# A change to a kernel

A Trainium2 kernel in Tile. Each change is traced through the code before it is run; then its result is given, and at the end why.

## The inputs

From the reference program:

~~~python
D_MODEL = 1024
BATCH = 1
SEQ = 1024
DEPTH = 2
GRID_W = 64
CTX_LEN = 256
HD = 64
D_A = D_MODEL // 2
D_B = D_MODEL - D_A
H_A = D_A // (2 * HD)
H_B = D_B // HD
QBLK = 128
WIN_R = 8
WIN_C = 16
ROPE_THETA = 10000.0
D_RNN = D_MODEL
N_RG_BLOCKS = 8
RG_BW = D_RNN // N_RG_BLOCKS
RG_C = 8.0
CONV_RNN = 4
D_FF = ((8 * D_MODEL // 3 + 127) // 128) * 128
CONV_FFN = 3
N_EVEN = (DEPTH + 1) // 2
N_ODD = DEPTH // 2
DEEPNORM_ALPHA = (2 * DEPTH) ** 0.25
DEEPNORM_BETA = (8 * DEPTH) ** -0.25
NORM_EPS = 1e-5
kernel_name = 'hybrid_diffattn_natten_rglru_dit'
_drawn_inputs = setup_inputs
def setup_inputs(seed: int = 0) -> dict:
    key = jax.random.key(seed)
    keys = list(jax.random.split(key, 40))
    f32 = jnp.float32
    def nrm(shape, scale):
        return jax.random.normal(keys.pop(), shape, f32) * scale
    u = jax.random.uniform(keys.pop(), (N_ODD, 2, D_RNN), f32, 0.81, 0.998)
    s = u ** (1.0 / RG_C)
    beta = DEEPNORM_BETA
    return {
        'x': nrm((BATCH, SEQ, D_MODEL), 1.0),
        'c': nrm((BATCH, D_MODEL), 1.0),
        'ctx': nrm((BATCH, CTX_LEN, D_MODEL), 1.0),
        'c_ctx': nrm((D_MODEL,), 1.0),
        'ada_w': nrm((DEPTH, D_MODEL, 6 * D_MODEL), 0.5 * D_MODEL ** -0.5),
        'ada_b': nrm((DEPTH, 6 * D_MODEL), 0.01),
        'ln1_g': 1.0 + nrm((DEPTH, D_MODEL), 0.02),
        'ln1_b': nrm((DEPTH, D_MODEL), 0.02),
        'ln2_g': 1.0 + nrm((DEPTH, D_MODEL), 0.02),
        'ln2_b': nrm((DEPTH, D_MODEL), 0.02),
        'ffn_w_up': nrm((DEPTH, D_MODEL, 2 * D_FF), D_MODEL ** -0.5),
        'ffn_conv_w': nrm((DEPTH, CONV_FFN, 2 * D_FF), CONV_FFN ** -0.5),
        'ffn_conv_b': nrm((DEPTH, 2 * D_FF), 0.01),
        'ffn_w_down': nrm((DEPTH, D_FF, D_MODEL), beta * D_FF ** -0.5),
        'att_w_in': nrm((N_EVEN, D_MODEL, 3 * (D_A + D_B)), D_MODEL ** -0.5),
        'att_w_out': nrm((N_EVEN, D_A + D_B, D_MODEL), beta * (D_A + D_B) ** -0.5),
        'diff_lq1': nrm((N_EVEN, HD), 0.1),
        'diff_lk1': nrm((N_EVEN, HD), 0.1),
        'diff_lq2': nrm((N_EVEN, HD), 0.1),
        'diff_lk2': nrm((N_EVEN, HD), 0.1),
        'diff_subln_g': 1.0 + nrm((N_EVEN, 2 * HD), 0.02),
        'na_rpb': nrm((N_EVEN, H_B, 2 * WIN_R - 1, 2 * WIN_C - 1), 0.02),
        'rnn_w_in': nrm((N_ODD, D_MODEL, 2 * D_RNN), D_MODEL ** -0.5),
        'rnn_conv_w': nrm((N_ODD, CONV_RNN, D_RNN), CONV_RNN ** -0.5),
        'rnn_conv_b': nrm((N_ODD, D_RNN), 0.01),
        'rg_a_param': jnp.log(s) - jnp.log1p(-s),
        'rg_wa': nrm((N_ODD, 2, N_RG_BLOCKS, RG_BW, RG_BW), RG_BW ** -0.5),
        'rg_ba': nrm((N_ODD, 2, N_RG_BLOCKS, RG_BW), 0.01),
        'rg_wx': nrm((N_ODD, 2, N_RG_BLOCKS, RG_BW, RG_BW), RG_BW ** -0.5),
        'rg_bx': nrm((N_ODD, 2, N_RG_BLOCKS, RG_BW), 0.01),
        'rnn_w_out': nrm((N_ODD, D_RNN, D_MODEL), beta * D_RNN ** -0.5),
    }
def setup_inputs(seed=0):
    import zlib
    import numpy as np
    out = dict(_drawn_inputs(seed))
    spreads = {}
    factors = {'ctx': 3.754,
     'ada_b': 5.01,
     'ffn_conv_b': 34.593,
     'diff_lq1': 8.0,
     'diff_lk1': 8.0,
     'diff_lq2': 8.0,
     'diff_lk2': 8.0,
     'diff_subln_g': 52.436,
     'na_rpb': 64.0,
     'rnn_conv_b': 8.0,
     'rg_ba': 64.0,
     'rg_bx': 64.0}
    for name, (base, spread) in spreads.items():
        noise = np.random.default_rng([zlib.crc32(name.encode()), seed]).standard_normal(out[name].shape)
        drawn = base * np.exp(spread * noise) if base else spread * noise
        out[name] = jnp.asarray(drawn.astype(out[name].dtype))
    for name, factor in factors.items():
        out[name] = (out[name] * factor).astype(out[name].dtype)
    return out
~~~

## The kernel

This version passes the check below. Parts that the changes do not touch are left out, as marked.

~~~python
import itertools
from contextlib import ExitStack
import numpy as np
import concourse.bass as bass
import concourse.tile as tile
from concourse import mybir
F32 = mybir.dt.float32
F32R = mybir.dt.float32r
AF = mybir.ActivationFunctionType
ALU = mybir.AluOpType
AX = mybir.AxisListType
PSUM = bass.MemoryType.PSUM
DRAM = bass.MemoryType.DRAM
P = 128
D = 1024
KD = D // P
TL = 1024
TC = 256
T = TL + TC
NT = T // P
NTL = TL // P
# ... lines 22 to 27 stand in the diff
NEG = -1e30
CHUNKS = ((0, 512), (512, 512), (1024, 256))
LCHUNKS = CHUNKS[:2]
KEEP = 2
KEEP_LAST = 3
FINISH = "VVVVMMDD"
C_LN = 0
C_FC = C_LN + 64
C_RC = C_FC + 352
C_RG = C_RC + 40
C_END = C_RG + 48
class Kernel:
    def __init__(self, nc, tc, es, a):
        self.nc, self.tc, self.a, self.es = nc, tc, a, es
        self.turns = {}
        self.pe_key = self.ld_key = None
        self.rooms = 0
        self.cast = None
        self.ahead = {}
        self.const = self.pool(es, "const", 1)
        self.ring = self.pool(es, "ring", 3)
        self.aring = None
        d = es.enter_context(tc.tile_pool(name="dram", bufs=1, space=DRAM))
        self.qk_s = [d.tile([2, P, T], F32, name=f"qk_s{i}", tag=f"qk_s{i}") for i in range(16)]
# ... lines 52 to 57 stand in the diff
    def pool(self, es, name, bufs, space=bass.MemoryType.SB, **kw):
        return es.enter_context(self.tc.tile_pool(name=name, bufs=bufs, space=space,
                                                  reuse_waits="tile", **kw))
    def ld(self, out, in_):
        i = self.nc.sync.dma_start(out=out, in_=in_)
        if self.ld_key:
            self.in_turn(self.ld_key, i)
    def st(self, out, in_):
        return self.nc.sync.dma_start(out=out, in_=in_)
    def in_turn(self, key, first, last=None):
        if key in self.turns:
            self.after(first, self.turns[key])
        self.turns[key] = last or first
# ... lines 71 to 73 left out
    def split(self, raw, h, l, sub=None):
        self.cast = self.nc.scalar.copy(h, raw)
        (sub or self.nc.vector).tensor_sub(l, raw, h.bitcast(F32))
    def load_split(self, pool, src, shape, tag, rbufs, bufs, sub=None, cast=None):
        raw = pool.tile(shape, F32, name=tag + "r", tag=tag + "r", bufs=rbufs)
# ... lines 79 to 87 left out
    def weight(self, src, shape=(P, KD, P), sub=None, cast=None):
        return self.load_split(self.ring, src, list(shape), "w", 3, 6, sub or self.nc.gpsimd, cast)
    def mm3(self, out, a, b, first=True, last=True, **kw):
        mm = self.nc.tensor.matmul
        i = mm(out, a[0], b[0], start=first, stop=False, **kw)
        mm(out, a[0], b[1], start=False, stop=False, **kw)
        j = mm(out, a[1], b[0], start=False, stop=last, **kw)
        if self.pe_key:
            self.in_turn(self.pe_key, i, j)
# ... lines 97 to 135 left out
    def fold(self, i, l_ln, ln, l_mod, sh, sc, n=2):
# ... lines 137 to 140 left out
        A, B = self.modA[i][:, :, :n], self.modB[i][:, :, :n]
# ... lines 142 to 144 left out
    def ada(self, pool, jobs, b):
        nc = self.nc
        nr = max(2 if l == 0 or part < 2 else 1 for l, part in jobs)
        rows = pool.tile([P, nr, D], F32, name="c_rows")
        self.ld(rows, self.a["c_rows"][:nr].unsqueeze(0).to_broadcast([P, nr, D]))
        nc.scalar.activation(rows, rows, AF.Silu)
        bias = pool.tile([P, 2, 6, KD], F32, name="ada_b")
        self.ld(bias, self.a["ada_b"])
        for l, part in jobs:
            n = 2 if l == 0 or part < 2 else 1
            assert n <= nr
            sums = pool.tile([P, KD, 2], F32, name="sums", tag="sums", bufs=2)
            for k in range(KD):
                w = self.ring.tile([P, D], F32, name="wr", tag="wr")
                self.ld(w, self.a["ada_w"][l, part, k])
                for s in range(n):
                    out = w if s == n - 1 else self.banks(b, w=D)
                    nc.vector.scalar_tensor_tensor(out, w, 1.0, rows[:, s], op0=ALU.mult, op1=ALU.mult,
                                                   accum_out=sums[:, k, s:s + 1])
                if k < KD - 1:
                    yield
            nc.vector.scalar_tensor_tensor(
                self.modc[l][:, part, :, :n], sums[:, :, :n], 1.0 if part in (1, 4) else 0.0,
                bias[:, l, part].unsqueeze(2).to_broadcast([P, KD, n]), op0=ALU.add, op1=ALU.add)
            if part in (2, 5):
                row = (pool.tile([KD, 2, P], F32, name="row", tag="row") if n == 2 else
                       self.ln.tile([P, 512], F32, name="m", tag="m", bufs=2)[:KD, :2 * P].rearrange(
                           "k (s c) -> k s c", s=2))
                ps = self.bank()[:KD, :n * P]
                for s in range(n):
                    nc.tensor.transpose(ps[:, s * P:(s + 1) * P], self.modc[l][:, part, :, s], self.ident)
                nc.scalar.copy(row[:, :n], ps.rearrange("k (s c) -> k s c", s=n))
                self.st(self.gate_s[l, part // 3, :, :n], row[:, :n])
            yield
    def rows_to_channels(self, pool, ps, bias, dsts):
        nc = self.nc
        rows = pool.tile([5, 512], F32, name="ada_rows", tag="ada_rows", bufs=2)
# ... lines 182 to 199 left out
        self.hl = pool.tile([P, KD, T], F32R, name="hl")
    def alloc_q(self, es, ctx):
        pool = self.pool(es, "hq", 1, side="right")
        two = lambda name, w=(KD // 2, 512): tuple(pool.tile([P, *w], F32R, name=name + i) for i in "hl")
# ... lines 204 to 206 left out
        tiles = [self.room4.tile([P, 2, 512], F32R, name="b12", tag=f"b12{k}") for k in range(KD // 2)]
        self.q["b12"] = tuple([t[:, i] for t in tiles] for i in range(2))
        raw = None if ctx else self.pool(es, "raw", 1, side="right")
        self.raw = None if ctx else [raw.tile([P, 2, 512], F32, name="raw", tag=f"raw{k}")
                                     for k in range(KD // 2)]
    def modulate_q(self, ys, t0, fold):
        nc = self.nc
        half, s = t0 // 4, int(t0 >= NTL)
        n, c0 = len(ys) * P, t0 % 4 * P
        A, B = self.modA[fold], self.modB[fold]
        for k in range(KD):
# ... lines 218 to 220 left out
            m = (self.raw[k][:, half, c0:c0 + n] if self.raw and k < KD // 2 else
                 self.ln.tile([P, 512], F32, name="m", tag="m", bufs=2)[:, :n])
# ... lines 223 to 231 left out
    def sums(self, es):
        K = range(KD // 2)
        add, sub = self.nc.vector.tensor_add, self.nc.vector.tensor_sub
        pool = self.pool(es, "hq1", 1)
        tiles = {(n, k): pool.tile([P, 2, 512], F32R, name=n, tag=f"{n}{k}")
# ... lines 237 to 246 left out
        def minus(n1, n2, k):
# ... lines 248 to 254 left out
            else:
                plus(t, h, n2, k, sub, sub)
            add(t, t, l)
            return t
        for k in K:
            self.split(minus("b12", "b11", k), *self.part("t1", k))
            yield
        for k in K:
            t, t2 = minus("b22", "b12", k), tmp()
            if self.raw:
                add(t2, t, self.raw[k][:, 0])
            else:
                plus(t2, t, "b11", k, add, add)
            self.split(t2, *self.part("t2", k))
            self.split(t, *self.part("t3", k))
            yield
        for k in K:
            t = minus("b21", "t2", k)
            tiles["t4", k] = self.room4.tile([P, 2, 512], F32R, name="t4", tag=f"b12{k}")
            self.split(t, tiles["t4", k][:, 0], tiles["t4", k][:, 1])
            if k == K[-1]:
# ... lines 276 to 281 stand in the diff
            self.mm3(out, (w[0][:, k], w[1][:, k]),
                     (self.hh[:, k, c0:c0 + cn], self.hl[:, k, c0:c0 + cn]), k == 0, k == KD - 1)
            next(more, None)
    def qkv(self, esa):
        nc, a = self.nc, self.a
        with ExitStack() as es:
            pool = self.pool(es, "qkv", 1)
            hh, hl, m = self.hh, self.hl, self.modc[0]
            self.spare((7,))
            with ExitStack() as es1:
                vp = self.pool(es1, "vproj", 1)
                wv = []
                def w_v(half, k):
                    raw = self.ring.tile([P, 512], F32, name="wvr", tag="wr")
# ... lines 296 to 302 stand in the diff
                    for k in ks:
                        self.mm3(ps, (hh[:, k, sl], hl[:, k, sl]), wv[8 * half + k], k == 0,
                                 k == KD - 1)
                    if k == KD - 1:
                        v = vp.tile([P, 512], F32, name="v", tag="v", bufs=2)
                        nc.scalar.copy(v, ps)
                        self.st(self.v_s[t, :, half * 512:half * 512 + 512], v)
                self.ld_key, self.pe_key = "start", "start_pe"
                for q in range(4):
                    rows = self.banks(7)
                    for c in range(4):
                        raw = self.sets[0].tile([P, 2, 512], F32, name="ada_raw",
                                                tag=("kh0", "kh1", "kl0", "kl1", "v")[(4 * q + c) % 5])
                        w = [self.ring.tile([P, 2, 512], F32R, name="w" + i, tag="wq", bufs=6)
                             for i in "hl"]
                        self.ld(raw, a["ada0"][q, :, 2 * c:2 * c + 2])
                        n = 2 if q == 0 and c in (0, 3) else 1
                        for i in range(n):
                            sl = slice(i * 2 // n, (i + 1) * 2 // n)
                            self.split(raw[:, sl], w[0][:, sl], w[1][:, sl],
# ... lines 323 to 332 left out
                    if q:
                        for t in range(3, 7):
                            v_part(0, t, self.banks(t), (2 * q - 1,))
                    for k in (2 * q, 2 * q + 1):
                        xr = self.sets[0].tile([P, T], F32, name="x_raw",
                                               tag=("qr", "kr", "qs0", "qs1")[k % 4])
                        self.ld(xr, a["xT"][:, k])
                        for t0, tn in CHUNKS if k % 2 == 0 else ((0, TL), (TL, TC)):
                            t1, s = t0 + tn, int(t0 >= TL)
                            nc.vector.tensor_scalar(xr[:, t0:t1], xr[:, t0:t1], m[:, 1, k, s:s + 1],
                                                    m[:, 0, k, s:s + 1], op0=ALU.mult, op1=ALU.add)
                            if k % 2 == 0:
                                self.split(xr[:, t0:t1], hh[:, k, t0:t1], hl[:, k, t0:t1])
                        if k % 2:
                            self.split(xr, hh[:, k], hl[:, k])
                        w_v(0, k)
                    for t in range(7):
                        v_part(0, t, self.banks(t), (2 * q,))
                for t in range(7):
# ... lines 352 to 365 stand in the diff
                cos = qp.tile([P, TL], F32, name="cos")
                sin = qp.tile([P, TL], F32, name="sin")
                cyc = itertools.cycle((4, 6, 7))
                self.spare((5,))
                self.ld(cos, a["cos"])
                self.ld(sin, a["sin"])
                shuf = [(i + 16) % 32 for i in range(32)]
                for n, i in enumerate((0, 4, 1, 5, 2, 6, 3, 7, 8, 12, 9, 13, 10, 14, 11, 15)):
                    w = self.weight(a["w_qk"][i], sub=nc.vector)
# ... lines 375 to 377 left out
                    if n == 15:
                        cyc = itertools.cycle((6, 7))
                        self.pe_key = "att_pe"
                        self.first = self.diff.unit(0, 0)
                        for _ in range(4):
                            next(self.first)
                    q = qp.tile([P, T], F32, name="q", tag="q", bufs=2)
# ... lines 385 to 405 left out
    def heads(self, n, out):
# ... lines 407 to 411 left out
        for m in range(2):
            rows = slice(m * 64, m * 64 + 64)
# ... lines 414 to 505 left out
        raw = self.ring.tile([P, D], F32, name="wr", tag="wr", bufs=3)
# ... lines 507 to 512 left out
        st = self.pool_a.tile([P, T], F32, name="st", tag="st", bufs=1)
# ... lines 514 to 523 left out
    def gates(self, pool, l, which, n):
        out = []
        for s in range(n):
            g = pool.tile([P, D], F32, name=f"g{s}")
            src = self.gate_s[l, which, :, s].unsqueeze(0)
            self.ld(g.rearrange("p (k c) -> p k c", k=KD), src.to_broadcast([P, KD, P]))
            out.append(g)
        return out
    def ln_vecs(self, pool, l, which, name="lnv"):
        out = []
        for i in range(2):
            t_ = pool.tile([P, D], F32, name=f"{name}{i}")
            self.bcast_row(t_, self.a["lnv"][l * 4 + which * 2 + i:l * 4 + which * 2 + i + 1])
            out.append(t_)
        return out
    def ln_tile(self, pool, y, x, last):
        nc = self.nc
        s4 = pool.tile([P, 4], F32, name="s4", tag="s4", bufs=4)
        sm, nm, sq, rs = (s4[:, i:i + 1] for i in range(4))
        nc.vector.scalar_tensor_tensor(y, x, ALPHA, y, op0=ALU.mult, op1=ALU.add, accum_out=sm)
        nc.vector.tensor_scalar_mul(nm, sm, -1.0 / D)
        nc.scalar.activation(x, y, AF.Square, bias=nm, accum_out=sq)
        nc.gpsimd.tensor_scalar(rs, sq, 1.0 / D, EPS, op0=ALU.mult, op1=ALU.add)
        nc.gpsimd.tensor_tensor(rs, rs, self.mhalf, op=ALU.pow)
        if not last:
            nc.vector.tensor_mul(nm, nm, rs)
            nc.scalar.activation(y, y, AF.Identity, scale=rs, bias=nm)
        return nm, rs
    def modulate(self, ys, t0, fold):
        nc = self.nc
        s = 0 if t0 < NTL else 1
        n = len(ys) * P
        A, B = self.modA[fold], self.modB[fold]
        sl = slice(t0 * P, t0 * P + n)
        for k in range(KD):
            pt = self.bank()
            for i, y in enumerate(ys):
                nc.tensor.transpose(pt[:, i * P:(i + 1) * P], y[:, k * P:(k + 1) * P], self.ident)
            m = self.ln.tile([P, 512], F32, name="m", tag="m", bufs=2)
            nc.scalar.activation(m[:, :n], pt[:, :n], AF.Identity, scale=A[:, k, s:s + 1],
                                 bias=B[:, k, s:s + 1])
            nc.vector.tensor_copy(self.hh[:, k, sl], m[:, :n])
            nc.vector.tensor_sub(self.hl[:, k, sl], m[:, :n], self.hh[:, k, sl].bitcast(F32))
            yield
    def spare(self, which):
        which = itertools.cycle(which)
        self.bank = lambda: self.banks(next(which))
    def banks(self, i, n=1, w=None):
        return self.pb[:, i * 512:i * 512 + (w or n * 512)]
    def proj_ln(self, src, w, nk, l, which, nt, x_in, x_out, nx, fold, sizes, more=(), held={},
                begun=None, early=False, quarters=False, norm_in=None):
        nc = self.nc
        left = []
# ... lines 577 to 586 stand in the diff
                if norm_in is not None:
                    nc.vector.tensor_mul(x, x, gi[0])
                    nc.vector.tensor_add(x, x, gi[1])
            for size in sizes:
                group, units = units[:size], units[size:]
                full = [t for t, half in group if half == 1]
                wanted = iter(full)
                t0, t1 = group[0][0], group[-1][0] + 1
                n = (t1 - t0) * P
                acc = [self.banks(i) for i in range(size)]
                self.spare(range(min(size, 7), 8))
                steps = 0
                ready = []
                before = self.chain(left)
                self.pe_key = "pj_first" if which == 0 and (l == 0 or t0 == 0) else None
                for k in range(nk):
                    if k == nk - 1:
                        for _ in more:
                            pass
# ... lines 606 to 613 stand in the diff
                    first = early and t0 == 0
                    if tail and t0 == 0:
                        ah, al = self.hh[:, k, :512], self.hl[:, k, :512]
                    else:
                        hl = (self.sets[0].tile([P, T], F32R, name="a", tag=("qs0", "kh0", "kl0")[k % 3])
                              if first else
                              self.aring.tile([P, T], F32R, name="a", tag=f"a{next(self.aslot)}"))
                        ah, al = hl[:, 0:512], hl[:, 512:1024]
                    if t0 == 0 and k in held:
                        ar = held[k]
                    else:
                        ar = (self.sets[0].tile([P, 512], F32, name="ar", tag=("qr", "kr", "v")[k % 3])
                              if first else
                              self.aring.tile([P, 512], F32, name="ar", tag="ar", bufs=3))
                        self.ld(ar[:, :n], src[k, :, t0 * P:t1 * P])
                    self.split(ar[:, :n], ah[:, :n], al[:, :n])
                    ready.append((k, ah, al, wh, wl))
# ... lines 631 to 637 stand in the diff
                        work = [(u, r) for u in range(size) for r in ready]
                        self.pe_key = f"pj{l}{which}"
                    ready = []
                    for u, (kk, ah, al, wh, wl) in work:
                        if steps % 2 and steps > 1:
                            next(more, None)
                        t, half = group[u]
                        ts = slice((t - t0) * P, (t - t0 + 1) * P)
                        hs = slice(half * 512, half * 512 + 512)
                        self.mm3(acc[u], (ah[:, ts], al[:, ts]), (wh[:, hs], wl[:, hs]),
                                 kk == 0, kk == nk - 1)
                        steps += 1
                        if steps >= 8 and steps % 4 == 0:
                            next(before, None)
                self.pe_key = None
                for _ in before:
                    pass
                if begun and t0 == 0:
# ... lines 656 to 694 stand in the diff
                        ys[t] = self.ln.tile([P, T], F32, name="y", tag=f"y{t % 5}")[:, :D]
                    nc.vector.tensor_mul(ys[t][:, hs], o, gt[t >= NTL][:, hs])
                    if half == 1 and not units:
                        norm(t)
                if units:
                    for t in full:
# ... lines 701 to 718 stand in the diff
                yield
            left.pop(0)
    def conv(self, c, u, cvw):
        nc, n = self.nc, u.shape[-1]
        nc.scalar.activation(c, u, AF.Identity, scale=cvw[:, 1:2], bias=cvw[:, 3:4])
        nc.vector.scalar_tensor_tensor(c[:, 1:], u[:, :n - 1], cvw[:, 0:1], c[:, 1:],
                                       op0=ALU.mult, op1=ALU.add)
        nc.vector.scalar_tensor_tensor(c[:, :n - 1], u[:, 1:], cvw[:, 2:3], c[:, :n - 1],
                                       op0=ALU.mult, op1=ALU.add)
    def quarters(self, j, l, order):
        nc, half = self.nc, KD // 2
        have = {}
        def load(part):
            r = self.ring.tile([P, KD, P], F32, name="wr", tag="wr")
            self.ld(r, self.a["w_up"][l, part * KF + j])
            have[f"a{part + 1}1"], have[f"a{part + 1}2"] = r[:, :half], r[:, half:]
# ... lines 735 to 737 left out
        yield
        def parts(x, sub):
            i = next(self.wslot)
            w = (self.ring.tile([P, 2, half, P], F32R, name="wq", tag="wq", bufs=6) if i < 6 else
                 self.aring.tile([P, T], F32R, name="aq", tag=f"a{i - 6}")[:, :D].rearrange(
# ... lines 743 to 745 left out
        def tmp():
            return self.aring.tile([P, 512], F32, name="sq", tag="ar", bufs=3).rearrange(
# ... lines 748 to 766 left out
    def ffn_up(self, l, nt, left, plain, lanes, jobs=()):
        nc, a = self.nc, self.a
        ctx, n = nt > NTL, nt * P
        left = self.chain(left)
        half = KD // 2
# ... lines 772 to 781 left out
        ends = lambda j: "v1" if j < plain else "cv" if ctx else "p4"
        wants = lambda i: (("a11", "a12") if i in ("cg", "g0", "g1") else ("a21", "a22")
                           if i in ("cv", "v0", "v1") else self.SEVEN[i][:1])
        with ExitStack() as es:
# ... lines 786 to 801 left out
            def lane(i):
                return self.ln.tile([P, T], F32, name="lane", tag=f"y{lanes[i]}")
            def copy(ps):
                t_ = self.ln.tile([P, 512], F32, name="m", tag="m", bufs=2)
                nc.scalar.copy(t_, ps)
                return t_
# ... lines 808 to 820 left out
            def bank(j, i):
                A, B, C = (3 * (j % 2) + b for b in range(3))
# ... lines 823 to 833 left out
            def finish(at, j, i):
                A, B, C = (self.banks(3 * (j % 2) + b) for b in range(3))
# ... lines 836 to 863 left out
                elif i == "p6":
                    small[j, 2] = copy(A)
                    if j == plain:
                        t_ = small.pop((j, 2))
                        nc.vector.tensor_add(t_, B, t_)
                        nc.vector.tensor_add(u[j, 0][:, 512:TL], C, t_)
                        gate(j)
                elif i == "p5":
                    small[j, 5] = copy(B if j == plain else C)
                elif i == "p7":
                    u[j, 1] = lane(2)
                    nc.vector.tensor_add(u[j, 1][:, 512:TL], A, small.pop((j, 5)))
                elif i == "p3":
                    if j > plain:
                        nc.vector.tensor_add(u[j, 0][:, 512:TL], C, small.pop((j, 2)))
                        gate(j)
                elif i == "p4":
                    nc.scalar.copy(u[j, 1][:, :512], A)
                    value(j)
                elif i == "cv" and j >= plain:
                    self.conv(c[j, 1][:, TL:], X[:, TC:], chan(j, 1))
                if i == ends(j):
                    g = u.pop((j, 0))
                    nc.vector.tensor_mul(g[:, :n], c.pop((j, 0))[:, :n], c.pop((j, 1))[:, :n])
# ... lines 888 to 894 stand in the diff
                w = made[j]
                self.pe_key = "up" if at < 4 else None
                if at == 4:
                    for _ in left:
                        pass
                    sums = self.sums(es)
                if i in ("g0", "v0", "g1", "v1"):
                    work = [(w[wn], self.part("b" + bn, k), k) for wn, bn in zip(
                        wants(i), ("11", "21") if i[1] == "0" else ("12", "22")) for k in range(half)]
                elif i in ("cg", "cv"):
                    work = [(w[wants(i)[k // half]], [x[:, k] for x in self.hc], k % half)
                            for k in range(KD)]
                else:
                    wn, hn = self.SEVEN[i]
                    if hn == "t4":
                        for _ in sums:
                            pass
                    work = [(w[wn], self.part(hn, k), k) for k in range(half)]
                begins = i[0] != "p" or i in ("p1", "p2", "p5") or j == plain and i == "p3"
                for at_k, (p, h, k) in enumerate(work):
                    self.mm3(bank(j, i), (p[:, 0, k], p[:, 1, k]), h, at_k == 0 and begins,
                             at_k == len(work) - 1, skip_group_check=True)
                    if at < 4 and 8 * at + at_k >= 12:
                        next(left, None)
                finish(at, j, i)
                if at >= 4 and i not in ("cg", "cv") and (at >= begin or made_sums < 2 * half):
                    next(sums, None)
# ... lines 922 to 931 stand in the diff
        es = ExitStack()
        pool = self.pool(es, "rnn", 1)
        ap = self.cv[:, C_RG:C_RG + 16]
        t16 = lambda n: pool.tile([P, 16], F32, name=n)
        z, e, s, q, ac, cf, pcf = (t16(n) for n in ("z", "e", "s", "q", "ac", "cf", "pcf"))
        nc.vector.tensor_scalar_mul(z, ap, -1.0)
        nc.vector.tensor_tensor(e, z, ap, op=ALU.min)
        nc.scalar.activation(e, e, AF.Exp)
# ... lines 940 to 949 left out
        nc.vector.scalar_tensor_tensor(z, ac, 2.0, z, op0=ALU.mult, op1=ALU.add)
# ... lines 951 to 953 left out
        px, py, pg = self.banks(0, w=T), self.banks(3, w=TL), self.banks(5, w=T)
# ... lines 955 to 957 left out
        def lane(i, n):
            j = {0: 0, 1: 1, 4: 2}.get(i)
            if j is None and n % 2:
                return big(f"lane{i}")
            if n % 2:
                return self.aring.tile([P, T], F32, name="lane", tag=f"a{j}")
            return self.ln.tile([P, T], F32, name="lane", tag=f"y{i}")
# ... lines 965 to 970 left out
        def gates(n, g, xs, x, yg):
# ... lines 972 to 1023 left out
        more = iter(())
        held = {}
        self.pe_key = "rnn_pe"
        for n in range(KD):
# ... lines 1028 to 1046 left out
            for t0, t1 in spans:
                for tap, sh in ((0, -2), (1, -1), (3, 1)):
                    lo, hi = max(t0, t0 - sh), min(t1, t1 - sh)
# ... lines 1050 to 1060 left out
            raw = self.aring.tile([P, 512], F32, name="ar", tag="ar", bufs=3)
# ... lines 1062 to 1064 left out
            more = gates(n, g, (xh, xl), x, gelu(n) if n == KD - 1 else None)
        self.pe_key = None
# ... lines 1067 to 1070 left out
    def run(self):
        a = self.a
        self.setup()
        esa = ExitStack()
        self.pb = self.pool(esa, "banks", 1, PSUM).tile([P, 8 * 512], F32, name="pb")
        es0 = ExitStack()
        self.sets = [self.pool(es0, "set0", 1, side="right")]
        with ExitStack() as es:
            with ExitStack() as es1:
                self.alloc_h(es1)
                self.qkv(es)
            self.sets.append(self.pool(es, "set1", 1))
            self.attention()
        self.aring = self.pool(esa, "aring", 1)
        self.aslot = itertools.cycle(range(3))
        self.wslot = itertools.cycle(range(9))
        self.ln = self.pool(esa, "ln", 1)
        esh = ExitStack()
        def begun():
            es0.close()
            self.alloc_q(esh, True)
        left = self.proj_ln(self.att_s, a["w_ao"], KD, 0, 0, NT, a["x"], self.x_s[0], NT, 0, (5, 5, 5, 5),
                            begun=begun, early=True, quarters=True)
        self.ffn_up(0, NT, left, 3, (0, 1, 2, 3, 4), [(1, p) for p in range(2, 6)])
        esh.close()
        self.fold(1, 0, 2, 1, 0, 1)
# ... lines 1097 to 1104 stand in the diff
            self.alloc_q(esh, False)
        left = self.proj_ln(self.r_s, a["w_ro"], KD, 1, 0, NTL, self.x_s[1], self.x_s[2], NTL, 2,
# ... lines 1107 to 1114 stand in the diff
        self.kn = kn
        self.heads, self.outs = [], {}
        for _ in kn.heads(0, self.heads):
            pass
        self.next = iter(())
    def ahead(self, h, b):
        kn = self.kn
        if b == 1:
            self.next = kn.heads(h + 1, self.heads)
            next(self.next)
        elif 1 < b < NTL:
            next(self.next, None)
    def unit(self, h, b):
        kn, nc = self.kn, self.kn.nc
        parts, v = self.heads[h]
        nt, n, nk, k0 = (1, T, NT, 0) if b < NTL else (2, TC, 2, NTL)
        small = lambda name, w: kn.pool_p.tile([P, w], F32, name=name, tag=name, bufs=4)
        nm, ss, rr, cf = small("nm", 4), small("ss", 4), small("rr", 4), small("cf", 2)
# ... lines 1133 to 1178 left out
        rs = pool.tile([P, 2], F32, name="rs", tag="rs", bufs=2)
# ... lines 1180 to 1204 left out
        self.slot, self.pair = 0, 4
# ... lines 1206 to 1237 left out
        self.slot = 2 - self.slot
        nu = 4 if j == NTL else 1
        nm, ss, rr = (kn.pool_p.tile([P, 4], F32, name=s, tag=s, bufs=4)[:, :nu] for s in ("nm", "ss", "rr"))
# ... lines 1241 to 1276 left out
        work = ((ba, 0, 4, 0), (bb, 4, 4 if j == NTL else 2, 4 * P if j == NTL else nr * GW))
# ... lines 1278 to 1357 left out
    ln = np.stack([np.stack([f["ln1_g"][l], f["ln1_b"][l], f["ln2_g"][l], f["ln2_b"][l]])
                   for l in range(2)])
# ... lines 1360 to 1373 left out
    up = low[:, :, np.maximum(np.arange(15) - 1, 0)]
# ... lines 1375 to 1407 left out
~~~

## The check

Each version is built for the chip and then run in the instruction-level simulator with its race detector on. The run must end, and the outputs must be finite and agree with the reference within bounds. A version can fail by a data race, a semaphore race, a deadlock, NaN or inf, wrong values, a read of memory that it has not written, or a refusal by the build. The simulator fills memory that was never written with NaN and refuses most reads of bytes that still belong to an earlier tile. Tile gives a tile its slot at its first write; tiles of one tag take their slots in the order in which the code first writes them, while other ready work may be reordered; a deadlock over slots is found when the kernel is built. The race detector takes semaphore waits and drains, with what follows from them, as order. Queue order serves between TensorE's matmuls and transposes, except in the row-tile case below; on another engine it does not order a compute instruction's write after an earlier compute instruction's read, whatever the distance. It also counts as data races, when nothing orders them, two engines on one PSUM bank and 32-partition quadrant, reads included; two matmuls from different row tiles of one tiling mode into one bank and quadrant; and two Pool instructions in which different Q7 cores both read or both write the same 16 partitions, the cores being counted from each operand's start partition. A wait on an engine's compute instruction covers its earlier compute instructions. Most reads of SBUF or PSUM bytes last written under another tensor's name are refused, padding included.

## Change 1, to the kernel above

~~~diff
--- before.py
+++ after.py
@@ -22,6 +22,7 @@
 GW = 64
 DFF = 2816
 KF = DFF // P
+HF = KF // 2
 ALPHA = float(np.float32((2 * 2) ** 0.25))
 EPS = 1e-5
 LAM0 = 0.8 - 0.6
@@ -52,6 +53,8 @@
         self.v_s = d.tile([NT, P, D], F32, name="v_s", tag="v_s")
         self.att_s = d.tile([KD, P, T], F32, name="att_s", tag="att_s")
         self.g_s = d.tile([KF, P, T], F32, name="g_s", tag="g_s")
+        self.tw_s = d.tile([2, HF, 2, P, D], F32, name="tw_s", tag="tw_s")
+        self.sa_s = d.tile([2, HF, 2, P, TL], F32, name="sa_s", tag="sa_s")
         self.x_s = [d.tile([NT, P, D], F32, name=f"x_s{i}", tag=f"x_s{i}") for i in range(3)]
         self.gate_s = d.tile([2, 2, KD, 2, P], F32, name="gate_s", tag="gate_s")
         self.r_s = d.tile([KD, P, TL], F32, name="r_s", tag="r_s")
@@ -276,6 +279,23 @@
                 es_t.close()
                 self.q["t4"] = tuple([tiles["t4", k][:, i] for k in K] for i in range(2))
             yield
+    def down_sums(self, pool, l, n, bufs):
+        sub = self.nc.vector.tensor_sub
+        for k in range(HF):
+            for c in range(0, 512, n):
+                view = lambda ap: ap.rearrange("p (h c) -> p h c", h=2)[:, :, c:c + n]
+                x, y = (pool.tile([P, 2, n], F32, name="tw", tag=f"tw{i}", bufs=bufs) for i in range(2))
+                self.ld(x, view(self.a["w_dn"][l, k]))
+                self.ld(y, view(self.a["w_dn"][l, HF + k]))
+                yield
+                w11, w12, w21, w22 = x[:, 0], x[:, 1], y[:, 0], y[:, 1]
+                sub(w11, w12, w11)
+                sub(w12, w22, w12)
+                sub(w22, w22, w11)
+                sub(w21, w21, w22)
+                self.st(view(self.tw_s[l, k, 0]), x)
+                self.st(view(self.tw_s[l, k, 1]), y)
+                yield
     def block(self, out, w, c0, cn, more=()):
         more = iter(more)
         for k in range(KD):
@@ -296,7 +316,7 @@
                     h = vp.tile([P, 512], F32R, name="wvh", tag=f"wvh{k}")
                     lo = vp.tile([P, 512], F32R, name="wvl", tag=f"wvl{k}")
                     self.ld(raw, a["w_v"][half, k])
-                    self.split(raw, h, lo, nc.gpsimd)
+                    self.split(raw, h, lo, nc.vector if half else nc.gpsimd)
                     wv.append((h, lo))
                 def v_part(half, t, ps, ks):
                     sl = slice(t * P, (t + 1) * P)
@@ -352,14 +372,17 @@
                     v_part(0, t, self.banks(t), (KD - 1,))
                 self.pe_key = None
                 self.setup2(vp)
-                self.ld_key = None
                 cyc = itertools.cycle(range(7))
+                sums = self.down_sums(vp, 0, 512, 2)
                 for t in range(7, NT):
                     v_part(0, t, self.banks(next(cyc)), range(KD))
                 for k in range(KD):
                     w_v(1, k)
                 for t in range(NT):
                     v_part(1, t, self.banks(next(cyc)), range(KD))
+                    for _ in itertools.islice(sums, 3):
+                        pass
+                self.ld_key = None
             with ExitStack() as es1:
                 qp = self.pool(es1, "qkproj", 1)
                 more = self.ada(qp, [(0, p) for p in (2, 3, 4, 5)] + [(1, 0), (1, 1)], 0)
@@ -577,10 +600,9 @@
         with ExitStack() as es:
             tail, more = more, iter(more)
             units = [(t, half) for t in range(nt) for half in range(2)]
-            pool = gt = gb = None
+            pool = gt = None
             es_rows = ExitStack()
             ys, xs = {}, {}
-            keep = KEEP_LAST if fold is None else KEEP
             def fetch(t):
                 x = xs[t] = pool.tile([P, D], F32, name="x", tag="x", bufs=4)
                 self.ld(x, x_in[t])
@@ -606,8 +628,6 @@
                     if gt is None and k == (nk - 1 if tail else 0):
                         pool = self.pool(es_rows, "pj", 1)
                         gt = self.gates(pool, l, which, 1 + (nt > NTL))
-                        if fold is None:
-                            gb = self.ln_vecs(pool, l, which)
                         if norm_in is not None:
                             gi = self.ln_vecs(pool, *norm_in, "in")
                     wh, wl = self.ahead.pop(k, None) or self.weight(w[k], (P, D), nc.vector)
@@ -631,7 +651,7 @@
                     if pool and not first and (k > 3 and k % 3 == 0 if nk > KD else 1 < k < nk - 1):
                         for t in itertools.islice(wanted, 1):
                             fetch(t)
-                    if not units and nk - keep <= k < nk - 1:
+                    if not units and nk - KEEP <= k < nk - 1:
                         continue
                     work = [(u, r) for r in ready for u in range(size)]
                     if len(ready) > 1:
@@ -656,39 +676,8 @@
                     begun()
                 for t in wanted:
                     fetch(t)
-                last = lambda t: fold is None and FINISH[t] in "DM"
-                sums = {}
                 def norm(t):
-                    sums[t] = self.ln_tile(pool, ys[t], xs.pop(t), last(t))
-                def rows(t):
-                    y = ys[t]
-                    if fold is not None:
-                        self.st(x_out[t], y)
-                        return
-                    if last(t):
-                        halves = [slice(i * 512, i * 512 + 512) for i in range(2)]
-                        nm, rs = sums[t]
-                        for hs in halves:
-                            nc.vector.scalar_tensor_tensor(y[:, hs], y[:, hs], nm, gb[0][:, hs],
-                                                           op0=ALU.add, op1=ALU.mult)
-                        if FINISH[t] == "M":
-                            for hs in halves:
-                                nc.scalar.mul(y[:, hs], y[:, hs], rs)
-                                nc.gpsimd.tensor_add(y[:, hs], y[:, hs], gb[1][:, hs])
-                            self.st(x_out[t], y)
-                            return
-                        for hs in halves:
-                            nc.vector.scalar_tensor_tensor(y[:, hs], y[:, hs], rs, gb[1][:, hs],
-                                                           op0=ALU.mult, op1=ALU.add)
-                            self.st(x_out[t][:, hs], y[:, hs])
-                        return
-                    left.append(scaled(t, y))
-                def scaled(t, y):
-                    nc.vector.tensor_mul(y, y, gb[0])
-                    yield
-                    nc.vector.tensor_add(y, y, gb[1])
-                    self.st(x_out[t], y)
-                    yield
+                    self.ln_tile(pool, ys[t], xs.pop(t), False)
                 for (t, half), o in zip(group, acc):
                     hs = slice(half * 512, half * 512 + 512)
                     if half == 0:
@@ -701,18 +690,35 @@
                         norm(t)
                 for t in full:
                     if t < nx:
-                        rows(t)
+                        self.st(x_out[t], ys[t])
                 if quarters:
                     for q in range(3):
                         part = [t for t in full if t // 4 == q]
                         if part:
                             left.append(self.modulate_q([ys[t] for t in part], part[0], fold))
-                elif fold is not None:
+                else:
                     for part in ([t for t in full if t < NTL], [t for t in full if t >= NTL]):
                         if part:
                             left.append(self.modulate([ys[t] for t in part], part[0], fold))
             es_rows.close()
         return left
+    def finish_rows(self, x_out, t, y, sums, gb):
+        nc = self.nc
+        halves = [slice(i * 512, i * 512 + 512) for i in range(2)]
+        nm, rs = sums
+        for hs in halves:
+            nc.vector.scalar_tensor_tensor(y[:, hs], y[:, hs], nm, gb[0][:, hs],
+                                           op0=ALU.add, op1=ALU.mult)
+        if FINISH[t] == "M":
+            for hs in halves:
+                nc.scalar.mul(y[:, hs], y[:, hs], rs)
+                nc.gpsimd.tensor_add(y[:, hs], y[:, hs], gb[1][:, hs])
+            self.st(x_out[t], y)
+            return
+        for hs in halves:
+            nc.vector.scalar_tensor_tensor(y[:, hs], y[:, hs], rs, gb[1][:, hs],
+                                           op0=ALU.mult, op1=ALU.add)
+            self.st(x_out[t][:, hs], y[:, hs])
     def chain(self, left):
         while left:
             for _ in left[0]:
@@ -888,7 +894,25 @@
                     u.pop((j, 1))
                     self.st(self.g_s[j, :, :n], g[:, :n])
                     del made[j], making[j]
+                    if j >= HF:
+                        both.append(g)
+                if len(both) == 1 and (i == "p1" or j == KF - 1 and i == ends(j)):
+                    f = lane(4)
+                    self.ld(f[:, :TL], self.g_s[j - HF - (i == "p1"), :, :TL])
+                    both.append(f)
+                if len(both) == 2 and (i == "p5" or j == KF - 1 and i == ends(j)):
+                    g, f = both
+                    both.clear()
+                    k = j - HF - (i == "p5")
+                    a11, a21, a12, a22 = f[:, :512], f[:, 512:TL], g[:, :512], g[:, 512:TL]
+                    nc.vector.tensor_add(a22, a21, a22)
+                    nc.vector.tensor_sub(a21, a11, a21)
+                    nc.vector.tensor_sub(a11, a22, a11)
+                    nc.vector.tensor_sub(a12, a12, a11)
+                    self.st(self.sa_s[l, k, 0], g[:, :TL])
+                    self.st(self.sa_s[l, k, 1], f[:, :TL])
             sums, made_sums = iter(()), 0
+            both = []
             for at, (j, i) in enumerate(seq):
                 for jj, ii in seq[at:at + self.AHEAD]:
                     make(jj, wants(ii))
@@ -922,10 +946,145 @@
                     made_sums += 1
                 if at >= begin + 30 and i not in ("cg", "cv"):
                     if jobs:
-                        more, jobs = self.ada(self.pool(es, "up", 1), jobs, 6), ()
+                        more, jobs = self.beside(jobs), ()
                     next(more, None)
             for _ in more:
                 pass
+    def beside(self, jobs):
+        with ExitStack() as es:
+            yield from self.ada(self.pool(es, "up", 1), jobs, 6)
+        with ExitStack() as es:
+            yield from self.down_sums(self.pool(es, "tw", 1), 1, 256, 1)
+    def down(self, l, nt, x_in, x_out, nx, fold, norm_in):
+        nc, w = self.nc, self.a["w_dn"][l]
+        es = ExitStack()
+        pool = self.pool(es, "pj", 1)
+        gt = self.gates(pool, l, 1, 1 + (nt > NTL))
+        gi = self.ln_vecs(pool, *norm_in, "in")
+        gb = None if fold is not None else self.ln_vecs(pool, l, 1)
+        ys, xs, sums, left = {}, {}, {}, []
+        last = lambda t: fold is None and FINISH[t] in "DM"
+        half = lambda i: slice(i * 512, i * 512 + 512)
+        H = NTL // 2
+        def fetch(t):
+            x = xs[t] = pool.tile([P, D], F32, name="x", tag="x", bufs=4)
+            self.ld(x, x_in[t])
+            nc.vector.tensor_mul(x, x, gi[0])
+            nc.vector.tensor_add(x, x, gi[1])
+        def put(t, i, sums_):
+            if t not in ys:
+                ys[t] = self.ln.tile([P, T], F32, name="y", tag=f"y{t % 5}")[:, :D]
+            nc.vector.tensor_mul(ys[t][:, half(i)], sums_, gt[t >= NTL][:, half(i)])
+        def norm(t):
+            sums[t] = self.ln_tile(pool, ys[t], xs.pop(t), last(t))
+            if t >= nx:
+                return
+            if fold is not None:
+                self.st(x_out[t], ys[t])
+            elif last(t):
+                self.finish_rows(x_out, t, ys[t], sums[t], gb)
+            else:
+                left.append(scaled(t))
+        def scaled(t):
+            y = ys[t]
+            nc.vector.tensor_mul(y, y, gb[0])
+            yield
+            nc.vector.tensor_add(y, y, gb[1])
+            self.st(x_out[t], y)
+            yield
+        def kept(name, u):
+            return pool.tile([P, 512], F32, name=name, tag=f"{name}{u}")
+        def run(acc, n, a, b, fresh, stop, want=(), keep=0):
+            want, before, ready, steps = iter(want), self.chain(left), [], 0
+            wide = acc[0][1] is not None
+            for k in range(n):
+                ar = self.aring.tile([P, 512], F32, name="ar", tag="ar", bufs=3)
+                hl = self.aring.tile([P, T], F32R, name="a", tag=f"a{next(self.aslot)}")
+                cols = TC if wide else 512
+                ah, al = hl[:, :cols], hl[:, 512:512 + cols]
+                self.ld(ar[:, :cols], a(k))
+                self.split(ar[:, :cols], ah, al)
+                if wide:
+                    wh, wl = self.weight(b(k), (P, D), nc.vector)
+                else:
+                    raw = self.ring.tile([P, 512], F32, name="wr", tag="wr")
+                    wq = self.ring.tile([P, 2, 512], F32R, name="wq", tag="wq", bufs=6)
+                    self.ld(raw, b(k))
+                    wh, wl = wq[:, 0], wq[:, 1]
+                    self.split(raw, wh, wl)
+                ready.append((k, ah, al, wh, wl))
+                if k > 1 and k % 2:
+                    for t in itertools.islice(want, 1):
+                        fetch(t)
+                if n - keep <= k < n - 1:
+                    continue
+                work = [(u, r) for r in ready for u in acc]
+                if len(ready) > 1:
+                    work = [(u, r) for u in acc for r in ready]
+                    self.pe_key = f"dn{l}"
+                ready = []
+                for (o, i, t), (kk, ah, al, wh, wl) in work:
+                    ts = slice(t * P, t * P + P)
+                    hs = slice(None) if i is None else half(i)
+                    self.mm3(o, (ah[:, ts], al[:, ts]), (wh[:, hs], wl[:, hs]), kk == 0 and fresh,
+                             kk == n - 1 and stop, skip_group_check=True)
+                    steps += 1
+                    if steps >= 4 and steps % 2 == 0:
+                        next(before, None)
+            self.pe_key = None
+            for t in want:
+                fetch(t)
+            for _ in before:
+                pass
+        A, B = ([(self.banks(i + s), None, i) for i in range(H)] for s in (0, 4))
+        g, sa, tw = self.g_s, self.sa_s[l], self.tw_s[l]
+        r1, r2 = half(0), half(1)
+        if nt > NTL:
+            tiles = range(NTL, nt)
+            acc = [(self.banks(4 + 2 * t + i), i, t) for t in range(2) for i in range(2)]
+            run(acc, KF, lambda k: g[k, :, TL:], lambda k: w[k], True, True, tiles)
+            for o, i, t in acc:
+                put(NTL + t, i, o)
+            for t in tiles:
+                norm(t)
+            left.append(self.modulate([ys[t] for t in tiles], NTL, fold))
+        self.spare((6, 7))
+        run(A, HF, lambda k: g[k, :, r1], lambda k: w[k][:, r1], True, False)
+        p1, p5 = ([kept(n, u) for u in range(H)] for n in ("p1", "p5"))
+        for o, _, u in A:
+            nc.scalar.copy(p1[u], o)
+        run(B, HF, lambda k: g[HF + k, :, r1], lambda k: w[HF + k][:, r1], True, True)
+        for o, _, u in B:
+            nc.vector.tensor_add(p1[u], o, p1[u])
+            put(u, 0, p1[u])
+        run(A, HF, lambda k: sa[k, 1, :, r1], lambda k: tw[k, 1, :, r2], False, False)
+        p1 = [kept("p1", u) for u in range(H)]
+        for o, _, u in A:
+            nc.scalar.copy(p1[u], o)
+        run(B, HF, lambda k: sa[k, 0, :, r2], lambda k: tw[k, 0, :, r1], True, True, range(H))
+        for o, _, u in B:
+            nc.scalar.copy(p5[u], o)
+            nc.vector.tensor_add(p1[u], p1[u], p5[u])
+        run(B, HF, lambda k: sa[k, 0, :, r1], lambda k: w[HF + k][:, r2], True, True)
+        for o, _, u in B:
+            nc.vector.tensor_add(p1[u], o, p1[u])
+            put(u, 1, p1[u])
+            norm(u)
+        if fold is not None:
+            left.append(self.modulate([ys[t] for t in range(H)], 0, fold))
+        run(A, HF, lambda k: sa[k, 1, :, r2], lambda k: tw[k, 0, :, r2], False, False)
+        for o, _, u in A:
+            nc.vector.tensor_add(p5[u], o, p5[u])
+        run(A, HF, lambda k: g[HF + k, :, r2], lambda k: tw[k, 1, :, r1], False, True, range(H, NTL),
+            KEEP if fold is not None else KEEP_LAST)
+        for o, _, u in A:
+            put(H + u, 0, o)
+            put(H + u, 1, p5[u])
+            norm(H + u)
+        if fold is not None:
+            left.append(self.modulate([ys[t] for t in range(H, NTL)], H, fold))
+        es.close()
+        return left
     def rnn(self, left):
         nc, a = self.nc, self.a
         left = self.chain(left)
@@ -1097,8 +1256,7 @@
         self.fold(2, 1, 0, 1, 3, 4, 1)
         es1 = ExitStack()
         self.alloc_h(es1, side="right")
-        left = self.proj_ln(self.g_s, a["w_dn"][0], KF, 0, 1, NT, self.x_s[0], self.x_s[1], NTL, 1,
-                            (6, 7, 7), norm_in=(0, 0))
+        left = self.down(0, NT, self.x_s[0], self.x_s[1], NTL, 1, (0, 0))
         more, held = self.rnn(left)
         def begun():
             es1.close()
@@ -1107,8 +1265,7 @@
                             (5, 6, 5), more, held, begun=begun, quarters=True, norm_in=(0, 1))
         self.ffn_up(1, NTL, left, 3, (3, 4, 0, 1, 2))
         esh.close()
-        self.proj_ln(self.g_s, a["w_dn"][1], KF, 1, 1, NTL, self.x_s[2], a["out"], NTL, None, (8, 8),
-                     norm_in=(1, 0))
+        self.down(1, NTL, self.x_s[2], a["out"], NTL, None, (1, 0))
         esa.close()
 class DiffAttention:
     def __init__(self, kn):
~~~

### Trace

1. The hunks in order.
- `HF = 11`.
- Two DRAM tiles, `tw_s` and `sa_s`.
- `down_sums`: tags `tw0`/`tw1`, four subtractions, two stores.
- `w_v`: the half-1 subtraction moves to VectorE.
- `qkv`: `ld_key` stays "start" for longer, and `sums` is stepped 3 times per `t`.
- `proj_ln` loses `gb`, `keep` and its `fold is None` arms; `finish_rows` becomes a method.
- `ffn_up.finish`: the list `both`, tile `f = lane(4)`, in-place sums stored to `sa_s`.
- `beside` opens pool "up", then "tw".
- `down`: banks 0-3 as A, 4-7 as B, with tags p1*, p5*, x, ar, a*, wr, wq.
- `run` calls `down` twice.

2. Are the weight sums right? With x = [B11|B12] and y = [B21|B22], `sub(w11, w12, w11)` gives T1 = B12-B11. `sub(w12, w22, w12)` still reads the old w12 and gives T3 = B22-B12. `sub(w22, w22, w11)` gives T2 = B22-T1, and `sub(w21, w21, w22)` gives B21-T2 = -T4. So `tw[k,0]` = [T1|T3] and `tw[k,1]` = [-T4|T2]. Operands are SBUF fp32 starting at partition 0, each output an exact alias of an input.

3. Are the activation sums right? f holds row k (A11|A21) and g row HF+k (A12|A22). In order: a22 = S1 = A21+A22, a21 = S3 = A11-A21, a11 = S2 = S1-A11, a12 = S4 = A12-S2. `sa[k,0]` = g = [S4|S1]; `sa[k,1]` = f = [S2|S3].

4. Seven products against `down`.
- A = A11·B11 = P1, copied to p1. B = P2, and p1+P2 = C11 goes to `put(u, 0, ...)`.
- A with `fresh` False adds S2·T2 (`sa[k,1,:,r1]`, `tw[k,1,:,r2]`): U2, copied to a new p1.
- B = S1·T1 = P5, copied to p5; p1 = U2+P5.
- B = S4·B22 = P3; p1+P3 = C12.
- A adds S3·T3: U3. p5 = U3+P5 = C22.
- A adds A22·(-T4): C21. Rows H+u take C21 in half 0 and C22 in half 1.
The signs agree.

5. Do banks 0-3 keep their written bits across the pauses? The PSUM page of the Trainium skill says a `first_mm` clears bits for its own bank and quadrants, and that ScalarE and VectorE writes leave the bits alone. Between P1 and P4 the other TensorE writes go to banks 4-7 (B) and to 6 and 7 (`self.spare((6, 7))`, for the transposes). A's bits survive, so `fresh` False accumulates. The mid-group reads are synchronised reads of `pb`, which Tile orders per bank.

6. Can transposes in banks 6 and 7 strike an open B group? The context `modulate` joins `left` before P1 and `for _ in before: pass` drains it inside that A run. The modulate of rows 0-3 is appended after P3 is evacuated and drained in the P7 run, again on A. The last one is returned to `rnn`, with `self.bank` on 6 and 7 at the moment `down` returns. There `pg` spans banks 5 to 7. The previous code left the spare at bank 7, also inside `pg`, with two modulates (16 yields) against 8 now. The lines that draw on `left` in `rnn` are left out; bank 6 is part of the same `pg` as bank 7, so any point where 7 is free of `pg` data is likely free at 6, though this stays unseen.

7. Does `both` pair the right rows? At j = 11's end g is appended. At (12, p1), f loads row 12-11-1 = 0; at (12, p5), k = 0. Middle: (16, p1) loads 4 for g of 15, k = 4. Last: at (21, p5) k = 9 clears the list; at ends(21) g is appended, f loads row 10, and the second test holds at once with k = 10. All 11 k are stored for both l. This needs p1 of j+1 to follow the end of j; `seq` is left out. `both = []` is set before the loop that calls `finish`.

8. Can the lanes lock? g now lives until p5 of the next j. Its last uses are among four VectorE operations and a store, needing only g and f. f waits for earlier work on its lane's tag and for the earlier store of the `g_s` row that it loads. So a later tile of g's tag waits on work that does not depend on it, and no cycle appears from the printed lines. The assignment of the other lanes is left out. The store of the original row, `self.st(self.g_s[j, :, :n], g[:, :n])`, precedes the in-place sums in the code, so Tile orders them.

9. Are `tw_s` and `sa_s` written before they are read? For l = 0, `down_sums` yields 22 times, and ten `islice(sums, 3)` steps give 30, so it finishes inside `vp`. For l = 1, `beside` runs it with n = 256: 11·2·2 = 44 yields, completed by `for _ in more`. Columns c:c+256 of both halves cover 0-1023. Every byte that `down` reads of these DRAM tiles is written under the same name.

10. Does the longer `ld_key` make a cycle? Loads are ordered as in the code. The third `tw0` load needs the first store, which depends on its own loads and subtractions only. Stores carry no key. `w_v(1, k)` precedes the sums and waits on half-0 matmuls that do not read the sums. No cycle.

11. Slots in `down`. x has 4 slots: rows 8 and 9 are normed before rows 0-3 load at k = 3, 5, 7, 9, and rows 4-7 load after those are normed. y tags: 8→y3, 9→y4, then 0-3→y0..y3, then 4→y4, 5→y0, 6→y1, 7→y2; each predecessor is finished before. Second p1 tiles reuse their tag after `put(u, 0, p1[u])`. With `keep` 3, the last run holds three a tiles (a0-a2), three wq of 6, and ar frees after its split.

12. Space. pj in `down(0)`: 8 (gates) + 8 (gi) + 16 (x) + 16 (p1, p5) = 48 KiB, beside ring 36, aring 21, ln 29 and hh/hl 80: 214 KiB plus const. That exceeds the page's approximate 208 KiB. But the passing `ffn_up` already puts ring 36, aring 21, ln 29, b12 16 and t1-t3 48 beside the other quarters and `hc`, which by the shapes is about as much, so the kernel's actual limit appears higher. The `vp` growth is 16 KiB; visible tiles come to about 210 KiB plus const. The "tw" pool, 4 KiB, follows "up", whose rows alone took 4 KiB. The totals cannot be formed exactly, since allocations are left out.

13. Tails. For `fold` None, rows 0-3 go to `scaled` and drain in the P7 run; rows 4-7 go to `finish_rows`, where `last` leaves nm unscaled, as (y+nm)·g·rs+b needs. In the wide run, lhsT columns 0-255 and weight halves go to banks 4+2t+i, matching `put(NTL + t, i, o)`. GpSimd in `finish_rows` touches SBUF only.

14. Weighing: no certain fault is found. The remaining risks are space in `vp` and `down(0)`, then the unseen lanes and `rnn` bank use. The riskiest new access is the accumulation into banks 0-3 across three pauses, closed by `self.spare((6, 7))` with B on banks 4-7. The forecast is that the version passes.

Verdict before the run: it passes the check (chance of passing: 80 in 100).

### Result

The version passed the check.

## Why change 1 passed

A near version deadlocked:

~~~text
DeadlockException: Deadlock detected!
Tile a_24021 (needed by I-24023, InstTensorCopy from kernel.py::78) is waiting for a slot of tag 'a2' of pool 'aring' (bufs=1); all of that tag's slots are held by a_23983.
If the tiles on a line above must be live at the same time, raise bufs= for their tag or give some of them another tag.
  line 1560, in kernel: with tile.TileContext(nc, schedule_with_timeline_sim=True) as tc:
~~~

From that version to this one:

~~~diff
--- before.py
+++ after.py
@@ -1017,5 +1017,5 @@
                     for t in itertools.islice(want, 1):
                         fetch(t)
-                if n - 1 - keep <= k < n - 1:
+                if n - keep <= k < n - 1:
                     continue
                 work = [(u, r) for r in ready for u in acc]
~~~

The tightest place is the last `run` of `down`, which holds back the `ready` entries of its last trips before it issues their matmuls. Each trip takes `hl` on `tag=f"a{next(self.aslot)}"`, and `self.aslot` cycles over three tags with one slot each (`self.pool(esa, "aring", 1)`).

In `down(1, ...)` `keep` is `KEEP_LAST` = 3 and `n` is 11. `if n - keep <= k < n - 1` skips k = 8 and 9, so k = 8, 9, 10 wait together: three tiles on three tags.

The near version's `n - 1 - keep` skips k = 7, 8 and 9. Four tiles are then wanted, and k = 10 takes the tag of k = 7. That slot is free only after the matmuls that read k = 7. They come after the `continue`, and with `work = [(u, r) for u in acc for r in ready]`, put in turn under `self.pe_key = f"dn{l}"`, the last of them follows the k = 10 matmul of u = 0. That matmul needs the new tile's split, so the wait closes.

The message says this: `a_24021` waits for `a2` of `aring`, held by `a_23983`. It names no trip; k = 10 over k = 7 is likely. With `KEEP` = 2 even the near condition holds only k = 8, 9, 10.

The rule, that a tag's slots must cover its live tiles, comes from the message; the count comes from the code. The build found the deadlock, so no program reached a chip.

The trace in hindsight. The forecast was right. Step 11 decided it: "With `keep` 3, the last run holds three a tiles (a0-a2)" is the count that the near version breaks. It did not add that there is no room for a fourth, and step 14 ranked another access as riskiest.

The yields (22 and 44), the 214 KiB and the row indices recount as written.

Steps 6, 7, 8 and 12 rested partly on left-out lines: `rnn`'s draws on `left`, the order of `seq`, the lanes, and the space totals; "the kernel's actual limit appears higher" was a guess. The pass settles that space and lanes fit in this build and that the simulator finds no bank conflict in `rnn`. It says nothing of a chip.

To carry over. When a change holds back loop trips before their matmuls are issued, count the trips live at once, the one that ends the hold included, against the slots of the tag cycle they use, for each value passed in.
